# A change to a kernel

A Trainium2 kernel in Tile. Each change is traced through the code before it is run; then its result is given, and at the end why.

## The reference

~~~python
import jax, jax.numpy as jnp
from jax import lax
import numpy as np
D_MODEL = 2048
BATCH = 1
SEQ = 512
DEPTH = 1
PLE_DIM = 256
MIX_WIDTH = D_MODEL
HG_KEY = 128
HG_VAL = 128
HG_WIDTH = MIX_WIDTH // 2
HG_HEADS = HG_WIDTH // HG_KEY
ATT_HEAD_DIM = 128
ATT_WIDTH = MIX_WIDTH - HG_WIDTH
ATT_HEADS = ATT_WIDTH // ATT_HEAD_DIM
DILATED_BRANCHES = ((128, 1), (512, 4), (2048, 16))
ATT_BLOCK = 128
CHUNK = 64
D_FF = 5632
CONV_WIDTH = 3
EPS = 1e-6
IN_SIZES = (HG_WIDTH, HG_WIDTH, HG_WIDTH, HG_WIDTH, ATT_WIDTH, ATT_WIDTH, ATT_WIDTH)
IN_COLS = sum(IN_SIZES)
kernel_name = 'hymba_style_hgrn2_dilated_attn_trunk'
def rms_norm(x, w):
    x32 = x.astype(jnp.float32)
    y = x32 * lax.rsqrt(jnp.mean(x32 * x32, axis=-1, keepdims=True) + EPS)
    return (y * w.astype(jnp.float32)).astype(x.dtype)
def hgrn2_mixer(q_raw, f_raw, i_raw, g_raw, lb, norm_w):
    B, S, _ = q_raw.shape
    f32 = jnp.float32
    q = jax.nn.silu(q_raw.astype(f32)).reshape(B, S, HG_HEADS, HG_KEY)
    lbh = lb.astype(f32).reshape(HG_HEADS, HG_KEY)
    f = lbh + (1.0 - lbh) * jax.nn.sigmoid(f_raw.astype(f32).reshape(B, S, HG_HEADS, HG_KEY))
    k = 1.0 - f
    logf = jnp.log(f)
    v = i_raw.astype(f32).reshape(B, S, HG_HEADS, HG_VAL)
    n_chunks = S // CHUNK
    def to_chunks(t):
        return t.reshape(B, n_chunks, CHUNK, HG_HEADS, t.shape[-1]).transpose(1, 0, 3, 2, 4)
    qc, kc, vc = to_chunks(q), to_chunks(k), to_chunks(v)
    bc = jnp.cumsum(to_chunks(logf), axis=3)
    causal = jnp.tril(jnp.ones((CHUNK, CHUNK), dtype=bool))
    def step(state, xs):
        qt, kt, vt, bt = xs
        inter = jnp.einsum('bhck,bhkv->bhcv', qt * jnp.exp(bt), state)
        rel = bt[:, :, :, None, :] - bt[:, :, None, :, :]
        decay = jnp.exp(jnp.where(causal[:, :, None], rel, -jnp.inf))
        scores = jnp.einsum('bhtk,bhsk,bhtsk->bhts', qt, kt, decay)
        intra = jnp.einsum('bhts,bhsv->bhtv', scores, vt)
        b_last = bt[:, :, -1, :]
        new_state = jnp.exp(b_last)[..., None] * state + jnp.einsum(
            'bhsk,bhsv->bhkv', kt * jnp.exp(b_last[:, :, None, :] - bt), vt)
        return new_state, inter + intra
    s0 = jnp.zeros((B, HG_HEADS, HG_KEY, HG_VAL), f32)
    _, oc = lax.scan(step, s0, (qc, kc, vc, bc))
    o = oc.transpose(1, 0, 3, 2, 4).reshape(B, S, HG_HEADS, HG_VAL)
    o = o * lax.rsqrt(jnp.mean(o * o, axis=-1, keepdims=True) + EPS)
    o = o.reshape(B, S, HG_WIDTH) * norm_w.astype(f32) * jax.nn.silu(g_raw.astype(f32))
    return o.astype(q_raw.dtype)
def dilated_branch(q, k, v, window, dilation):
    B, Sp, H, E = q.shape
    span = window // dilation
    nb = Sp // dilation // ATT_BLOCK
    def to_blocks(t):
        return t.reshape(B, nb, ATT_BLOCK, dilation, H, E).transpose(0, 3, 4, 1, 2, 5)
    def with_prev(t):
        prev = jnp.pad(t[:, :, :, :-1], ((0, 0), (0, 0), (0, 0), (1, 0), (0, 0), (0, 0)))
        return jnp.concatenate([prev, t], axis=4)
    qb = to_blocks(q)
    kw, vw = with_prev(to_blocks(k)), with_prev(to_blocks(v))
    s = jnp.einsum('brhnqe,brhnke->brhnqk', qb, kw) * (E ** -0.5)
    qi = jnp.arange(ATT_BLOCK)[:, None]
    kj = jnp.arange(2 * ATT_BLOCK)[None, :]
    dist = ATT_BLOCK + qi - kj
    blk = jnp.arange(nb)[:, None, None]
    valid = (dist >= 0) & (dist <= span) & ((blk > 0) | (kj >= ATT_BLOCK)[None])
    s = jnp.where(valid, s, -jnp.inf)
    lse = jax.nn.logsumexp(s, axis=-1)
    o = jnp.einsum('brhnqk,brhnke->brhnqe', jnp.exp(s - lse[..., None]), vw)
    o = o.transpose(0, 3, 4, 1, 2, 5).reshape(B, Sp, H, E)
    lse = lse.transpose(0, 3, 4, 1, 2).reshape(B, Sp, H)
    return o, lse
def dilated_attention_mixer(q_raw, k_raw, v_raw):
    B, S, _ = q_raw.shape
    unit = ATT_BLOCK * max(d for _, d in DILATED_BRANCHES)
    Sp = -(-S // unit) * unit
    def prep(t):
        t = t.astype(jnp.float32).reshape(B, S, ATT_HEADS, ATT_HEAD_DIM)
        return jnp.pad(t, ((0, 0), (0, Sp - S), (0, 0), (0, 0)))
    q, k, v = prep(q_raw), prep(k_raw), prep(v_raw)
    branches = [dilated_branch(q, k, v, w, d) for w, d in DILATED_BRANCHES]
    outs = jnp.stack([o for o, _ in branches])
    lses = jnp.stack([l for _, l in branches])
    wts = jax.nn.softmax(lses, axis=0)
    o = jnp.einsum('nbsh,nbshe->bshe', wts, outs)[:, :S]
    return o.reshape(B, S, ATT_WIDTH).astype(q_raw.dtype)
def conv_gated_mlp(u, w_up, conv_w, conv_b, w_down):
    S = u.shape[1]
    up = u @ w_up
    pad = jnp.pad(up, ((0, 0), (CONV_WIDTH - 1, 0), (0, 0)))
    up = conv_b + sum(pad[:, j:j + S] * conv_w[j] for j in range(CONV_WIDTH))
    gate, val = jnp.split(up, 2, axis=-1)
    return (jax.nn.gelu(gate, approximate=True) * val) @ w_down
def setup_inputs(seed: int = 0) -> dict:
    key = jax.random.key(seed)
    ks = jax.random.split(key, 20)
    f32 = jnp.float32
    def nrm(k, shape, scale):
        return jax.random.normal(k, shape, f32) * scale
    def gain(k, shape):
        return 1.0 + 0.05 * jax.random.normal(k, shape, f32)
    L = DEPTH
    return {
        'x': nrm(ks[0], (BATCH, SEQ, D_MODEL), 1.0),
        'p': nrm(ks[1], (DEPTH, BATCH, SEQ, PLE_DIM), 1.0),
        'ln_mix_pre': gain(ks[2], (L, D_MODEL)),
        'w_in': nrm(ks[3], (L, D_MODEL, IN_COLS), D_MODEL ** -0.5),
        'lb_logits': nrm(ks[4], (L, HG_WIDTH), 0.1),
        'hgrn_norm': gain(ks[5], (L, HG_WIDTH)),
        'w_out': nrm(ks[6], (L, MIX_WIDTH, D_MODEL), MIX_WIDTH ** -0.5),
        'ln_mix_post': gain(ks[7], (L, D_MODEL)),
        'ln_ffn_pre': gain(ks[8], (L, D_MODEL)),
        'w_up': nrm(ks[9], (L, D_MODEL, 2 * D_FF), D_MODEL ** -0.5),
        'conv_w': nrm(ks[10], (L, CONV_WIDTH, 2 * D_FF), CONV_WIDTH ** -0.5),
        'conv_b': nrm(ks[11], (L, 2 * D_FF), 0.02),
        'w_down': nrm(ks[12], (L, D_FF, D_MODEL), D_FF ** -0.5),
        'ln_ffn_post': gain(ks[13], (L, D_MODEL)),
        'w_pe': nrm(ks[14], (L, PLE_DIM, D_MODEL), PLE_DIM ** -0.5),
        'w_pg': nrm(ks[15], (L, D_MODEL, D_MODEL), D_MODEL ** -0.5),
    }
def reference(x, p, ln_mix_pre, w_in, lb_logits, hgrn_norm, w_out, ln_mix_post,
              ln_ffn_pre, w_up, conv_w, conv_b, w_down, ln_ffn_post, w_pe, w_pg):
    lb_all = jnp.cumsum(jax.nn.softmax(lb_logits.astype(jnp.float32), axis=0), axis=0)
    lb_all = lb_all - lb_all[0]
    split_at = [int(c) for c in np.cumsum(IN_SIZES)[:-1]]
    h = x
    for l in range(DEPTH):
        u = rms_norm(h, ln_mix_pre[l])
        hq, hf, hi, hg, aq, ak, av = jnp.split(u @ w_in[l], split_at, axis=-1)
        o_rec = hgrn2_mixer(hq, hf, hi, hg, lb_all[l], hgrn_norm[l])
        o_att = dilated_attention_mixer(aq, ak, av)
        mixed = jnp.concatenate([o_rec, o_att], axis=-1) @ w_out[l]
        h = h + rms_norm(mixed, ln_mix_post[l])
        y = conv_gated_mlp(rms_norm(h, ln_ffn_pre[l]), w_up[l], conv_w[l], conv_b[l], w_down[l])
        h = h + rms_norm(y, ln_ffn_post[l])
        h = h + (p[l] @ w_pe[l]) * jax.nn.sigmoid(h @ w_pg[l])
    return h
_drawn_inputs = setup_inputs
def setup_inputs(seed=0):
    import zlib
    import numpy as np
    out = dict(_drawn_inputs(seed))
    spreads = {}
    factors = {'conv_b': 3.571}
    for name, (base, spread) in spreads.items():
        noise = np.random.default_rng([zlib.crc32(name.encode()), seed]).standard_normal(out[name].shape)
        drawn = base * np.exp(spread * noise) if base else spread * noise
        out[name] = __import__('jax').numpy.asarray(drawn.astype(out[name].dtype))
    for name, factor in factors.items():
        out[name] = (out[name] * factor).astype(out[name].dtype)
    return out
~~~

## The kernel

This version passes the check below. Parts that the changes do not touch are left out, as marked.

~~~python
from contextlib import ExitStack
import numpy as np
import concourse.bass as bass
import concourse.tile as tile
from concourse import mybir
from concourse.masks import make_identity
from concourse._compat import with_exitstack
F32 = mybir.dt.float32
F32R = mybir.dt.float32r
BF16 = mybir.dt.bfloat16
I32 = mybir.dt.int32
AF = mybir.ActivationFunctionType
ALU = mybir.AluOpType
PSUM = bass.MemoryType.PSUM
P = 128
S = 512
D = 2048
TT = S // P
KB = D // P
DFF = 5632
NFB = DFF // P
HG = 8
AH = 8
CH = 64
EPS = 1e-6
SCALE = P ** -0.5
# ... lines 27 to 46 left out
    return np.stack(out, axis=1).astype(np.int32)
@with_exitstack
def trunk(ctx, tc, x, p, ln_mix_pre, w_in, lb_logits, hgrn_norm, w_out, ln_mix_post,
# ... lines 50 to 54 left out
    const = ctx.enter_context(tc.tile_pool(name="const", bufs=1))
    rawp = ctx.enter_context(tc.tile_pool(name="rawp", bufs=2))
    splitp = ctx.enter_context(tc.tile_pool(name="splitp", bufs=4))
    slots = ctx.enter_context(tc.tile_pool(name="slots", bufs=1))
    mix_dram = tc.dram_tile([HG + AH, P, S], F32, name="mix_dram")
    h_dram = tc.dram_tile([S, D], F32, name="h_dram")
    ident = const.tile([P, P], F32, name="ident")
    make_identity(nc, ident)
    neg_half = const.tile([P, TT], F32, name="neg_half")
    nc.gpsimd.memset(neg_half, -0.5)
    def power(dst, ss, n, count):
        nc.gpsimd.tensor_scalar(ss, ss, 1.0 / count, EPS, op0=ALU.mult, op1=ALU.add)
# ... lines 67 to 75 stand in the diff
            lo = splitp.tile([P, step, ncol], F32R, tag="lo", name=f"lo_{name}_{k0}")
            with tc.high_priority(PRI_W):
# ... lines 78 to 85 stand in the diff
                for b in range(nblk):
# ... lines 87 to 96 stand in the diff
        for u in range(nkb // unit):
            for k0, step, hi, lo in weight_unit(w, r0 + u * unit * P, c0, unit, S, f"{name}_{u}"):
                for t, cols in enumerate(toks):
                    for i in range(step):
                        kb = u * unit + k0 + i
                        ah, al = act(kb)
                        nc.tensor.matmul(ps[t], ah[:, cols], hi[:, i, :], start=kb == 0, stop=False)
                        nc.tensor.matmul(ps[t], ah[:, cols], lo[:, i, :], start=False, stop=False)
                        nc.tensor.matmul(ps[t], al[:, cols], hi[:, i, :], start=False, stop=kb == nkb - 1)
        return ps
    def slot_view(tiles, per):
        return lambda kb: (tiles[kb // per][:, kb % per, 0, :], tiles[kb // per][:, kb % per, 1, :])
    full = [slice(t * P, (t + 1) * P) for t in range(TT)]
    half = [slice(0, P), slice(P, 2 * P)]
# ... lines 111 to 120 stand in the diff
    oml_c = const.tile([P, HG], F32, name="oml_c")
    norm_c = const.tile([P, HG], F32, name="norm_c")
    zeros = const.tile([P, S], BF16, name="zeros")
    nc.gpsimd.memset(zeros, 0.0)
    ones = const.tile([P, 1], F32, name="ones")
    nc.gpsimd.memset(ones, 1.0)
    with tc.tile_pool(name="pre", bufs=2) as pre:
        ln_b = pre.tile([P, D], F32, bufs=1, name="ln_b")
# ... lines 129 to 155 stand in the diff
        nc.vector.tensor_copy(lg, hps[:, :HG])
        dl = pre.tile([P, HG], F32, bufs=1, name="dl")
        nc.vector.tensor_tensor(dl, lg, lg, op=ALU.subtract)
        nc.scalar.activation(dl, dl, AF.Exp)
        inv = pre.tile([P, HG], F32, bufs=1, name="inv")
        nc.vector.reciprocal(inv, dl)
        nc.vector.tensor_tensor(dl, dl, inv, op=ALU.mult)
        nc.vector.tensor_tensor(lb_c, dl, dl, op=ALU.subtract)
# ... lines 164 to 178 stand in the diff
        nc.gpsimd.memset(reset.rearrange("p (c k) -> p c k", k=CH)[:, :, 0:1], 0.0)
# ... lines 180 to 186 stand in the diff
                with tc.high_priority(PRI_E):
                    nc.scalar.copy(v.rearrange("p a b -> p (a b)"), ps[t])
# ... lines 189 to 195 stand in the diff
                with tc.high_priority(PRI_E):
                    sg = hg.tile([P, S], F32, tag="sg", bufs=3, name=f"qs{pr}_{j}")
                    nc.scalar.activation(sg, ps[j], AF.Sigmoid)
                    nc.vector.tensor_tensor(q, ps[j], sg, op=ALU.mult)
# ... lines 200 to 206 stand in the diff
                g = hg.tile([P, S], F32, tag="g", bufs=3, name=f"g{pr}_{j}")
                with tc.high_priority(PRI_E):
                    sg = hg.tile([P, S], F32, tag="sg", bufs=3, name=f"gs{pr}_{j}")
                    nc.scalar.activation(sg, ps[j], AF.Sigmoid)
                    nc.vector.scalar_tensor_tensor(g, ps[j], norm_c[:, hh : hh + 1], sg, op0=ALU.mult, op1=ALU.mult)
# ... lines 212 to 218 stand in the diff
                k = hg.tile([P, S], F32, tag="k", bufs=3, name=f"k{pr}_{j}")
                b = hg.tile([P, S], F32, tag="b", bufs=3, name=f"b{pr}_{j}")
                with tc.high_priority(PRI_E):
                    f = hg.tile([P, S], F32, tag="sg", bufs=3, name=f"fs{pr}_{j}")
                    nc.scalar.activation(f, ps[j], AF.Sigmoid)
                    nc.vector.tensor_scalar(f, f, oml_c[:, hh : hh + 1], lb_c[:, hh : hh + 1], op0=ALU.mult, op1=ALU.add)
# ... lines 225 to 230 left out
        def mix(hh, q, k, b, g, vs):
            n = f"m{hh}"
            hl = hh % 4
            chunks = lambda ap: ap.rearrange("p (c k) -> p c k", k=CH)
# ... lines 235 to 241 stand in the diff
            diag = sc[:, 0:13:4, :]
            dsb = hg.tile([P, TT], F32, tag="dsb", name=f"{n}_dsb")
            nc.vector.tensor_copy(dsb, dps[:, :TT])
            nc.vector.tensor_tensor(
                diag, ident.unsqueeze(1).to_broadcast([P, TT, P]), dsb.unsqueeze(2).to_broadcast([P, TT, P]), op=ALU.mult
            )
            for li, h in enumerate(LEVELS):
                d = hg.tile([P, 2, S], F32, tag="d", bufs=2, name=f"{n}_d{h}")
                if h == 2:
# ... lines 251 to 253 left out
                    dk = d[:, 1, :].rearrange("p (a e) -> p a e", e=4)
                    nc.vector.tensor_tensor(dq, bv, ref, op=ALU.subtract)
                    nc.vector.tensor_scalar(d[:, 1, :], d[:, 0, :], -1.0, None, op0=ALU.mult)
# ... lines 257 to 263 stand in the diff
                        diag, lmask[:, li, :].unsqueeze(1).to_broadcast([P, TT, P]), sps
                    )
                    continue
# ... lines 267 to 270 left out
                zl, zr = sp(z)[:, :, 0, :], sp(z)[:, :, 1, :]
                nc.vector.tensor_tensor(zl, ref, bl, op=ALU.subtract)
                nc.vector.tensor_tensor(zr, br, ref, op=ALU.subtract)
# ... lines 274 to 280 stand in the diff
                        start=True, stop=True,
                    )
                nc.vector.copy_predicated(
# ... lines 284 to 292 left out
            nc.vector.tensor_tensor(
                chunks(e[:, 1, :]), bc[:, :, CH - 1 : CH].to_broadcast([P, S // CH, CH]), bc, op=ALU.subtract
            )
            nc.scalar.activation(e[:, 0, :], b, AF.Exp)
            nc.scalar.activation(e[:, 1, :], e[:, 1, :], AF.Exp)
            nc.scalar.activation(ec, bc[:, :, CH - 1], AF.Exp)
# ... lines 299 to 305 stand in the diff
                    ke[:, t * P : t * P + CH], qe[:, t * P + CH : (t + 1) * P], start=True, stop=True,
                )
            nc.vector.tensor_copy(diag[0:CH, :, CH:P], xps[0:CH, 0:2, :].rearrange("p a (b c) -> p (a b) c", c=CH))
            odd = lambda ap: ap.rearrange("p (a e k) -> p a e k", e=2, k=CH)[:, :, 1, :]
            even = lambda ap: ap.rearrange("p (a e k) -> p a e k", e=2, k=CH)[:, :, 0, :]
            ecv = ec.rearrange("p (a e) -> p a e", e=2)
            nc.vector.tensor_tensor(odd(qe), odd(qe), ecv[:, :, 0:1].to_broadcast([P, TT, CH]), op=ALU.mult)
            nc.vector.tensor_tensor(even(ke), even(ke), ecv[:, :, 1:2].to_broadcast([P, TT, CH]), op=ALU.mult)
            nc.tensor.matmul(xps[:, 2, :], ke[:, full[0]], qe[:, full[1]], start=True, stop=True)
            nc.tensor.matmul(xps[:, 3, :], ke[:, full[2]], qe[:, full[3]], start=True, stop=True)
# ... lines 316 to 327 stand in the diff
                    nc.tensor.matmul(
                        ops[:, t, :], sc[:, 4 * s + t - s, :], vs[s][:, hl, :],
                        start=False, stop=s == t, skip_group_check=True,
                    )
            ss = hg.tile([P, TT], F32, tag="ss", name=f"{n}_ss")
            rs = hg.tile([P, TT], F32, tag="rs", name=f"{n}_rs")
            on = hg.tile([P, TT, P], F32, tag="on", bufs=2, name=f"{n}_on")
            for t in range(TT):
                nc.scalar.activation(on[:, t, :], ops[:, t, :], AF.Square, accum_out=ss[:, t : t + 1])
# ... lines 337 to 353 stand in the diff
                mix(pr * 2 + j, qs[j], fs[j][0], fs[j][1], gs[j], vs)
# ... lines 355 to 365 stand in the diff
                with tc.high_priority(PRI_E):
# ... lines 367 to 453 stand in the diff
                t = th * 2 + j
                st = wo.tile([P, 8], F32, tag="st", bufs=4, name=f"st{th}_{j}")
                nc.vector.tensor_reduce(st[:, 0:1], sq[j][:, 0:4], axis=mybir.AxisListType.X, op=ALU.add)
                power(st[:, 1:2], st[:, 0:1], 1, D)
# ... lines 458 to 465 left out
                nc.vector.tensor_reduce(st[:, 2:3], sq[j][:, 4:8], axis=mybir.AxisListType.X, op=ALU.add)
                power(st[:, 3:4], st[:, 2:3], 1, D)
                for n in range(4):
                    nn = slice(n * 512, (n + 1) * 512)
                    u2 = wo.tile([P, S], F32, tag="u2", name=f"u2{t}_{n}")
# ... lines 471 to 477 stand in the diff
    u2_act = slot_view(u2T, 4)
# ... lines 479 to 487 stand in the diff
            col = lambda j: conv_c[:, j, c : c + 1]
            nc.scalar.activation(t, ps, AF.Identity, bias=col(3), scale=col(2))
# ... lines 490 to 497 stand in the diff
                    t = conv(ps[j], pr * 2 + j, f"cg{pr}_{j}")
                    g = ml.tile([P, S], F32, tag="gate", bufs=4, name=f"gate{pr}_{j}")
                    nc.scalar.activation(g, t, AF.Gelu_apprx_tanh)
# ... lines 501 to 507 stand in the diff
            for j in range(2):
                with tc.high_priority(PRI_E):
                    t = conv(ps[j], NFB + pr * 2 + j, f"cv{pr}_{j}")
                    nc.vector.tensor_tensor(t, t, gates[j], op=ALU.mult)
                    b = (pr % 2) * 2 + j
                    split_to(gT[g][:, b, 0, :], gT[g][:, b, 1, :], t)
        def accumulate(ps, t, n, g):
            nn = slice(n * 512, (n + 1) * 512)
            with tc.high_priority(PRI_E):
                if g == 0:
                    nc.scalar.copy(yacc[:, t, nn], ps)
                else:
                    nc.vector.tensor_tensor(yacc[:, t, nn], yacc[:, t, nn], ps, op=ALU.add)
# ... lines 521 to 562 stand in the diff
                junk = fin.tile([P, S], F32, tag="junk", bufs=1, name=f"fj{t}_{n}")
                nc.scalar.activation(junk, yacc[:, t, nn], AF.Square, accum_out=st[:, n : n + 1])
            nc.vector.tensor_reduce(st[:, 4:5], st[:, 0:4], axis=mybir.AxisListType.X, op=ALU.add)
            power(st[:, 5:6], st[:, 4:5], 1, D)
            for n in range(4):
                nn = slice(n * 512, (n + 1) * 512)
                hp = fin.tile([P, S], F32, tag="hp", name=f"hp{t}_{n}")
# ... lines 570 to 590 stand in the diff
                        sg = fin.tile([P, S], F32, tag="sg", name=f"sg{t}_{n}")
                        nc.scalar.activation(sg, pg[j], AF.Sigmoid)
                        nc.vector.tensor_tensor(sg, sg, pe[j], op=ALU.mult)
                        nc.vector.tensor_tensor(sg, sg, yacc[:, t, nn], op=ALU.add)
# ... lines 595 to 599 left out
def kernel(**inputs):
# ... lines 601 to 605 left out
    for name in _INS + list(consts):
        a = np.ascontiguousarray(inputs[name] if name in inputs else consts[name])
        arrays[f"in_{name}"] = a
        args.append(nc.dram_tensor(f"in_{name}", a.shape, mybir.dt.from_np(a.dtype), kind="ExternalInput").ap())
    args.append(nc.dram_tensor("out_0", (1, S, D), F32, kind="ExternalOutput").ap())
# ... lines 611 to 614 left out
~~~

## The check

Each version is built for the chip and then run in the instruction-level simulator with its race detector on. The run must end, and the outputs must be finite and agree with the reference within bounds. A version can fail by a data race, a semaphore race, a deadlock, NaN or inf, wrong values, a read of memory that it has not written, or a refusal by the build. The simulator fills memory that was never written with NaN and refuses most reads of bytes that still belong to an earlier tile. Tile gives a tile its slot at its first write; tiles of one tag take their slots in the order in which the code first writes them, while other ready work may be reordered; a deadlock over slots is found when the kernel is built. The race detector takes semaphore waits and drains, with what follows from them, as order. Queue order serves between TensorE's matmuls and transposes, except in the row-tile case below; on another engine it does not order a compute instruction's write after an earlier compute instruction's read, whatever the distance. It also counts as data races, when nothing orders them, two engines on one PSUM bank and 32-partition quadrant, reads included; two matmuls from different row tiles of one tiling mode into one bank and quadrant; and two Pool instructions in which different Q7 cores both read or both write the same 16 partitions, the cores being counted from each operand's start partition. A wait on an engine's compute instruction covers its earlier compute instructions. Most reads of SBUF or PSUM bytes last written under another tensor's name are refused, padding included.

## Change 1, to the kernel above

~~~diff
--- before.py
+++ after.py
@@ -67,9 +67,15 @@
         nc.gpsimd.tensor_tensor(dst, ss, neg_half[:, :n], op=ALU.pow)
     def act_slot(tag, name, tokens=S):
         return slots.tile([P, D // tokens, 2, tokens], F32R, tag=tag, name=name)
-    def weight_unit(w, r0, c0, nk, ncol, name):
+    loaded = {}
+    def load_unit(w, r0, c0, nk, ncol, name):
         raw = rawp.tile([P, nk, ncol], F32, tag="raw", name=f"raw_{name}")
         nc.sync.dma_start(raw, w[r0 : r0 + nk * P, c0 : c0 + ncol].rearrange("(k p) n -> p k n", p=P))
+        loaded[name] = raw
+    def weight_unit(w, r0, c0, nk, ncol, name):
+        if name not in loaded:
+            load_unit(w, r0, c0, nk, ncol, name)
+        raw = loaded.pop(name)
         step = max(1, nk // 2)
         for k0 in range(0, nk, step):
             hi = splitp.tile([P, step, ncol], F32R, tag="hi", name=f"hi_{name}_{k0}")
@@ -78,8 +84,9 @@
                 nc.scalar.copy(hi, raw[:, k0 : k0 + step, :])
                 nc.vector.tensor_tensor(lo, raw[:, k0 : k0 + step, :], hi.bitcast(F32), op=ALU.subtract)
             yield k0, step, hi, lo
-    def project_cols(w, c0, nblk, act, pool, name):
-        ps = [pool.tile([P, S], F32, tag="acc", name=f"ps_{name}_{b}") for b in range(nblk)]
+    def project_cols(w, c0, nblk, act, pool, name, tok=slice(0, S), ps=None):
+        if ps is None:
+            ps = [pool.tile([P, S], F32, tag="acc", name=f"ps_{name}_{b}") for b in range(nblk)]
         nk = 16 // nblk
         for u in range(KB // nk):
             for k0, step, hi, lo in weight_unit(w, u * nk * P, c0, nk, nblk * P, f"{name}_{u}"):
@@ -87,10 +94,11 @@
                     cols = slice(b * P, (b + 1) * P)
                     for i in range(step):
                         kb = u * nk + k0 + i
-                        ah, al = act(kb)
-                        nc.tensor.matmul(ps[b], hi[:, i, cols], ah, start=kb == 0, stop=False)
-                        nc.tensor.matmul(ps[b], hi[:, i, cols], al, start=False, stop=False)
-                        nc.tensor.matmul(ps[b], lo[:, i, cols], ah, start=False, stop=kb == KB - 1)
+                        ah, al = (a[:, tok] for a in act(kb))
+                        o = ps[b][:, tok]
+                        nc.tensor.matmul(o, hi[:, i, cols], ah, start=kb == 0, stop=False)
+                        nc.tensor.matmul(o, hi[:, i, cols], al, start=False, stop=False)
+                        nc.tensor.matmul(o, lo[:, i, cols], ah, start=False, stop=kb == KB - 1)
         return ps
     def project_rows(w, r0, c0, nkb, act, toks, pool, name, tag="acc", unit=4):
         ps = [pool.tile([P, S], F32, tag=tag, name=f"ps_{name}_{t}") for t in range(len(toks))]
@@ -111,10 +119,11 @@
     def split_to(hi_out, lo_out, src):
         nc.scalar.copy(hi_out, src)
         nc.vector.tensor_tensor(lo_out, src, hi_out.bitcast(F32), op=ALU.subtract)
+    C_Q, C_F, C_I, C_G = 0, 1024, 2048, 3072
+    C_AQ, C_AK, C_AV = 4096, 5120, 6144
     uT = [act_slot(f"A{i}", f"uT{i}") for i in range(4)]
-    mixer = ctx.enter_context(ExitStack())
-    acc1 = mixer.enter_context(tc.tile_pool(name="acc1", bufs=4, space=PSUM))
-    aux1 = mixer.enter_context(tc.tile_pool(name="aux1", bufs=4, space=PSUM))
+    acc = ctx.enter_context(tc.tile_pool(name="acc", bufs=4, space=PSUM))
+    aux = ctx.enter_context(tc.tile_pool(name="aux", bufs=4, space=PSUM))
     cols_c = const.tile([P, 4 * 2 * NFB], F32, name="cols_c")
     conv_c = cols_c.rearrange("p (j c) -> p j c", j=4)
     lb_c = const.tile([P, HG], F32, name="lb_c")
@@ -129,27 +138,50 @@
         xts = []
         for t in range(TT):
             xt = pre.tile([P, D], F32, tag="xt", bufs=4, name=f"xt{t}")
-            nc.sync.dma_start(xt, x[0, t * P : (t + 1) * P, :])
+            for c in range(0, D, D if t else S):
+                w = D if t else S
+                nc.sync.dma_start(xt[:, c : c + w], x[0, t * P : (t + 1) * P, c : c + w])
             xts.append(xt)
             if t == 0:
                 nc.sync.dma_start(ln_b, ln_mix_pre[0:1, :].partition_broadcast(P))
+            if t < 2:
+                load_unit(w_in[0], t * S, C_I, 4, S, f"hi0_{t}")
         for t in range(TT):
             xs = pre.tile([P, D], F32, tag="xs", name=f"xs{t}")
             ss = pre.tile([P, 1], F32, tag="ss", name=f"ss{t}")
             rs = pre.tile([P, 1], F32, tag="rs", name=f"rs{t}")
-            nc.scalar.activation(xs, xts[t], AF.Square, accum_out=ss)
+            if t == 0:
+                s4 = pre.tile([P, 4], F32, bufs=1, name="s4")
+                for g in range(4):
+                    gg = slice(g * S, (g + 1) * S)
+                    nc.scalar.activation(xs[:, gg], xts[t][:, gg], AF.Square, accum_out=s4[:, g : g + 1])
+                nc.vector.tensor_reduce(ss, s4, axis=mybir.AxisListType.X, op=ALU.add)
+            else:
+                nc.scalar.activation(xs, xts[t], AF.Square, accum_out=ss)
+            ahead = 3 if t else 0
+            xl = [None] * 4
+            for g in range(ahead):
+                gg = slice(g * S, (g + 1) * S)
+                xl[g] = pre.tile([P, S], F32, tag="xl", bufs=6, name=f"xl{t}_{g}")
+                nc.gpsimd.tensor_tensor(xl[g], xts[t][:, gg], ln_b[:, gg], op=ALU.mult)
             power(rs, ss, 1, D)
-            nc.vector.scalar_tensor_tensor(xs, xts[t], rs[:, 0:1], ln_b, op0=ALU.mult, op1=ALU.mult)
             for g in range(4):
-                ps = aux1.tile([P, 4, P], F32, tag="aux", name=f"xtr{t}_{g}")
+                gg = slice(g * S, (g + 1) * S)
+                if g < ahead:
+                    nc.vector.tensor_scalar(xs[:, gg], xl[g], rs[:, 0:1], None, op0=ALU.mult)
+                else:
+                    nc.vector.scalar_tensor_tensor(
+                        xs[:, gg], xts[t][:, gg], rs[:, 0:1], ln_b[:, gg], op0=ALU.mult, op1=ALU.mult
+                    )
+                ps = aux.tile([P, 4, P], F32, tag="aux", name=f"xtr{t}_{g}")
                 for i in range(4):
                     kb = g * 4 + i
                     nc.tensor.transpose(ps[:, i, :], xs[:, kb * P : (kb + 1) * P], ident)
                 split_to(uT[g][:, :, 0, full[t]], uT[g][:, :, 1, full[t]], ps)
         hrow = pre.tile([2 * HG, P], F32, bufs=1, name="hrow")
-        nc.sync.dma_start(hrow[0:HG, :], lb_logits.rearrange("a (h k) -> (a h) k", k=P))
-        nc.sync.dma_start(hrow[HG : 2 * HG, :], hgrn_norm.rearrange("a (h k) -> (a h) k", k=P))
-        hps = aux1.tile([P, S], F32, tag="aux", name="hps")
+        nc.gpsimd.dma_start(hrow[0:HG, :], lb_logits.rearrange("a (h k) -> (a h) k", k=P))
+        nc.gpsimd.dma_start(hrow[HG : 2 * HG, :], hgrn_norm.rearrange("a (h k) -> (a h) k", k=P))
+        hps = aux.tile([P, S], F32, tag="aux", name="hps")
         nc.tensor.transpose(hps[:, : 2 * HG], hrow, ident[: 2 * HG, : 2 * HG])
         nc.vector.tensor_copy(norm_c, hps[:, HG : 2 * HG])
         lg = pre.tile([P, HG], F32, bufs=1, name="lg")
@@ -164,15 +196,13 @@
         nc.vector.tensor_scalar(oml_c, lb_c, -1.0, 1.0, op0=ALU.mult, op1=ALU.add)
         crow = pre.tile([2 * NFB, 4, P], F32, bufs=1, name="crow")
         for j in range(3):
-            nc.sync.dma_start(crow[:, j, :], conv_w[0, j, :].rearrange("(c k) -> c k", k=P))
-        nc.sync.dma_start(crow[:, 3, :], conv_b[0, :].rearrange("(c k) -> c k", k=P))
-        cps = aux1.tile([P, 4, 2 * NFB], F32, tag="aux", name="cps")
+            nc.gpsimd.dma_start(crow[:, j, :], conv_w[0, j, :].rearrange("(c k) -> c k", k=P))
+        nc.gpsimd.dma_start(crow[:, 3, :], conv_b[0, :].rearrange("(c k) -> c k", k=P))
+        cps = aux.tile([P, 4, 2 * NFB], F32, tag="aux", name="cps")
         for j in range(4):
             nc.tensor.transpose(cps[:, j, :], crow[:, j, :], ident[: 2 * NFB, : 2 * NFB])
         nc.vector.tensor_copy(conv_c, cps)
     u_act = slot_view(uT, 4)
-    C_Q, C_F, C_I, C_G = 0, 1024, 2048, 3072
-    C_AQ, C_AK, C_AV = 4096, 5120, 6144
     with tc.tile_pool(name="hg", bufs=2) as hg:
         reset = hg.tile([P, S], F32, bufs=1, name="reset")
         nc.gpsimd.memset(reset, 1.0)
@@ -180,7 +210,7 @@
         lmask = hg.tile([P, len(LEVELS), P], I32, bufs=1, name="lmask")
         nc.sync.dma_start(lmask, c_level)
         def evac_v(grp):
-            ps = project_rows(w_in[0], 0, C_I + grp * 512, KB, u_act, full, acc1, f"hi{grp}")
+            ps = project_rows(w_in[0], 0, C_I + grp * 512, KB, u_act, full, acc, f"hi{grp}")
             vs = []
             for t in range(TT):
                 v = hg.tile([P, 4, P], F32, tag="v", bufs=8, name=f"hv{grp}_{t}")
@@ -189,7 +219,7 @@
                 vs.append(v)
             return vs
         def evac_q(pr):
-            ps = project_cols(w_in[0], C_Q + pr * 256, 2, u_act, acc1, f"hq{pr}")
+            ps = project_cols(w_in[0], C_Q + pr * 256, 2, u_act, acc, f"hq{pr}")
             res = []
             for j in range(2):
                 q = hg.tile([P, S], F32, tag="q", bufs=3, name=f"q{pr}_{j}")
@@ -200,7 +230,7 @@
                 res.append(q)
             return res
         def evac_g(pr):
-            ps = project_cols(w_in[0], C_G + pr * 256, 2, u_act, acc1, f"hg{pr}")
+            ps = project_cols(w_in[0], C_G + pr * 256, 2, u_act, acc, f"hg{pr}")
             res = []
             for j in range(2):
                 hh = pr * 2 + j
@@ -212,7 +242,7 @@
                 res.append(g)
             return res
         def evac_f(pr):
-            ps = project_cols(w_in[0], C_F + pr * 256, 2, u_act, acc1, f"hf{pr}")
+            ps = project_cols(w_in[0], C_F + pr * 256, 2, u_act, acc, f"hf{pr}")
             res = []
             for j in range(2):
                 hh = pr * 2 + j
@@ -235,7 +265,7 @@
             tiles = lambda ap: ap.rearrange("p (a t) -> p a t", t=P)
             qk = hg.tile([P, S], F32, tag="qk", bufs=1, name=f"{n}_qk")
             nc.gpsimd.tensor_tensor(qk, q, k, op=ALU.mult)
-            dps = aux1.tile([P, S], F32, tag="aux", name=f"{n}_dps")
+            dps = aux.tile([P, S], F32, tag="aux", name=f"{n}_dps")
             for t in range(TT):
                 nc.tensor.matmul(dps[:, t : t + 1], qk[:, full[t]], ones, start=True, stop=True)
             sc = hg.tile([P, 13, P], F32, tag="sc", bufs=2, name=f"{n}_sc")
@@ -257,7 +287,7 @@
                     nc.scalar.activation(d, d, AF.Exp)
                     nc.vector.tensor_tensor(d[:, 0, :], d[:, 0, :], q, op=ALU.mult)
                     nc.vector.tensor_tensor(d[:, 1, :], d[:, 1, :], k, op=ALU.mult)
-                    sps = aux1.tile([P, TT, P], F32, tag="aux", name=f"{n}_s{h}")
+                    sps = aux.tile([P, TT, P], F32, tag="aux", name=f"{n}_s{h}")
                     for t in range(TT):
                         nc.tensor.matmul(sps[:, t, :], d[:, 1, full[t]], d[:, 0, full[t]], start=True, stop=True)
                     nc.vector.copy_predicated(
@@ -274,7 +304,7 @@
                 nc.scalar.activation(z, z, AF.Exp)
                 nc.vector.tensor_tensor(zl, zl, sp(k)[:, :, 0, :], op=ALU.mult)
                 nc.vector.tensor_tensor(zr, zr, sp(q)[:, :, 1, :], op=ALU.mult)
-                sps = aux1.tile([P, TT, CH], F32, tag="aux", name=f"{n}_s{h}")
+                sps = aux.tile([P, TT, CH], F32, tag="aux", name=f"{n}_s{h}")
                 for t in range(TT):
                     nc.tensor.matmul(
                         sps[:, t, :].rearrange("p (a h) -> p a h", h=h), z[:, full[t]], sp(z[:, full[t]])[:, :, 1, :],
@@ -299,7 +329,7 @@
             qe, ke = e[:, 0, :], e[:, 1, :]
             nc.vector.tensor_tensor(qe, qe, q, op=ALU.mult)
             nc.vector.tensor_tensor(ke, ke, k, op=ALU.mult)
-            xps = aux1.tile([P, TT, P], F32, tag="aux", name=f"{n}_x")
+            xps = aux.tile([P, TT, P], F32, tag="aux", name=f"{n}_x")
             for t in range(TT):
                 nc.tensor.matmul(
                     xps[0:CH, t // 2, (t % 2) * CH : (t % 2 + 1) * CH],
@@ -316,12 +346,13 @@
             nc.scalar.copy(sc[:, 1:10:8, :], xps[:, 2:4, :])
             nc.vector.tensor_scalar(ke[:, full[0]], ke[:, full[0]], ec[:, 2:3], ec[:, 3:4], op0=ALU.mult, op1=ALU.mult)
             nc.vector.tensor_scalar(qe[:, full[3]], qe[:, full[3]], ec[:, 4:5], ec[:, 5:6], op0=ALU.mult, op1=ALU.mult)
-            yps = aux1.tile([P, TT, P], F32, tag="aux", name=f"{n}_y")
+            yps = aux.tile([P, TT, P], F32, tag="aux", name=f"{n}_y")
             nc.tensor.matmul(yps[:, 0:2, :], ke[:, full[0]], qe[:, 2 * P : 4 * P], start=True, stop=True)
             nc.tensor.matmul(yps[:, 2:4, :], ke[:, full[1]], qe[:, 2 * P : 4 * P], start=True, stop=True)
             nc.scalar.copy(sc[:, 2:4, :], yps[:, 0:2, :])
             nc.scalar.copy(sc[:, 5:7, :], yps[:, 2:4, :])
-            ops = aux1.tile([P, TT, P], F32, tag="aux", name=f"{n}_o")
+            flush()
+            ops = aux.tile([P, TT, P], F32, tag="aux", name=f"{n}_o")
             nc.tensor.matmul(ops.rearrange("p a b -> p (a b)"), zeros[:, :P], zeros, start=True, stop=True)
             for t in range(TT):
                 for s in range(t + 1):
@@ -337,17 +368,26 @@
             power(rs, ss, TT, P)
             for t in range(TT):
                 nc.vector.tensor_scalar(on[:, t, :], ops[:, t, :], rs[:, t : t + 1], None, op0=ALU.mult)
-            tps = aux1.tile([P, TT, P], F32, tag="aux", name=f"{n}_t")
+            pending.append((hh, on, g))
+        def flush():
+            if not pending:
+                return
+            hh, on, g = pending.pop()
+            n = f"m{hh}"
+            tps = aux.tile([P, TT, P], F32, tag="aux", name=f"{n}_t")
             for t in range(TT):
                 nc.tensor.transpose(tps[:, t, :], on[:, t, :], ident)
             og = hg.tile([P, S], F32, tag="og", bufs=2, name=f"{n}_og")
             nc.vector.tensor_tensor(og, tps.rearrange("p a b -> p (a b)"), g, op=ALU.mult)
             nc.gpsimd.dma_start(mix_dram[hh], og)
         vs = None
+        pending = []
         for pr in range(HG // 2):
             if pr % 2 == 0:
                 vs = evac_v(pr // 2)
+                flush()
             qs = evac_q(pr)
+            flush()
             fs = evac_f(pr)
             gs = evac_g(pr)
             for j in range(2):
@@ -355,11 +395,12 @@
     slots_b = ctx.enter_context(tc.tile_pool(name="slots_b", bufs=1))
     def b_slot(i, name, tokens=S):
         return slots_b.tile([P, D // tokens, 2, tokens], F32R, tag=f"B{i}", name=name)
+    mst = ctx.enter_context(tc.tile_pool(name="mst", bufs=2))
     with tc.tile_pool(name="at", bufs=2) as at:
         dmask = at.tile([P, S], F32, bufs=1, name="dmask")
         nc.sync.dma_start(dmask, c_dist)
         def evac_plain(c0, nm, tag):
-            ps = project_cols(w_in[0], c0, 2, u_act, acc1, nm)
+            ps = project_cols(w_in[0], c0, 2, u_act, acc, nm)
             res = []
             for j in range(2):
                 r = at.tile([P, S], F32, tag=tag, bufs=3, name=f"{nm}_{j}")
@@ -367,87 +408,98 @@
                     nc.scalar.copy(r, ps[j])
                 res.append(r)
             return res
-        def attend(ah, q, k, vs):
-            n = f"a{ah}"
-            hl = ah % 4
-            pT = at.tile([P, TT, S], F32, tag="pT", bufs=1, name=f"{n}_pT")
+        def attend(heads, qs, ks, vs, direct):
+            pTs = [at.tile([P, 13, P], F32, tag="pT", bufs=2, name=f"a{h}_pT") for h in heads]
             for t in range(TT):
                 w = (t + 1) * P
-                sps = aux1.tile([P, S], F32, tag="aux", name=f"{n}_s{t}")
-                nc.tensor.matmul(sps[:, :w], q[:, full[t]], k[:, :w], start=True, stop=True)
-                sm = at.tile([P, S], F32, tag="sm", name=f"{n}_sm{t}")
-                st = at.tile([P, 4], F32, tag="st", bufs=4, name=f"{n}_st{t}")
-                nc.vector.tensor_tensor_reduce(
-                    out=sm[:, :w], in0=sps[:, :w], in1=dmask[:, S - w :], scale=1.0, scalar=-3e38,
-                    op0=ALU.add, op1=ALU.max, accum_out=st[:, 0:1],
-                )
-                nc.vector.tensor_scalar(st[:, 1:2], st[:, 0:1], -SCALE, None, op0=ALU.mult)
-                nc.scalar.activation(sm[:, :w], sm[:, :w], AF.Exp, bias=st[:, 1:2], scale=SCALE, accum_out=st[:, 2:3])
-                nc.vector.reciprocal(st[:, 3:4], st[:, 2:3])
-                nc.vector.tensor_scalar(sm[:, :w], sm[:, :w], st[:, 3:4], None, op0=ALU.mult)
-                tps = aux1.tile([P, TT, P], F32, tag="aux", name=f"{n}_t{t}")
-                for s in range(t + 1):
-                    nc.tensor.transpose(tps[:, s, :], sm[:, full[s]], ident)
-                nc.vector.tensor_copy(pT[:, : t + 1, full[t]], tps[:, : t + 1, :])
-            ops = aux1.tile([P, S], F32, tag="aux", name=f"{n}_o")
-            for s in range(TT):
-                nc.tensor.matmul(
-                    ops[:, s * P :], vs[s][:, hl, :], pT[:, s, s * P :], start=s == 0, stop=s == TT - 1,
-                    skip_group_check=True,
-                )
-            og = at.tile([P, S], F32, tag="og", name=f"{n}_og")
-            nc.scalar.copy(og, ops)
-            nc.gpsimd.dma_start(mix_dram[HG + ah], og)
+                for h, q, k, pT in zip(heads, qs, ks, pTs):
+                    n = f"a{h}"
+                    sps = aux.tile([P, S], F32, tag="aux", name=f"{n}_s{t}")
+                    nc.tensor.matmul(sps[:, :w], q[:, full[t]], k[:, :w], start=True, stop=True)
+                    sm = at.tile([P, S], F32, tag="sm", bufs=4, name=f"{n}_sm{t}")
+                    st = at.tile([P, 4], F32, tag="st", bufs=8, name=f"{n}_st{t}")
+                    nc.vector.tensor_tensor_reduce(
+                        out=sm[:, :w], in0=sps[:, :w], in1=dmask[:, S - w :], scale=1.0, scalar=-3e38,
+                        op0=ALU.add, op1=ALU.max, accum_out=st[:, 0:1],
+                    )
+                    nc.vector.tensor_scalar(st[:, 1:2], st[:, 0:1], -SCALE, None, op0=ALU.mult)
+                    nc.scalar.activation(
+                        sm[:, :w], sm[:, :w], AF.Exp, bias=st[:, 1:2], scale=SCALE, accum_out=st[:, 2:3]
+                    )
+                    nc.vector.reciprocal(st[:, 3:4], st[:, 2:3])
+                    nc.vector.tensor_scalar(sm[:, :w], sm[:, :w], st[:, 3:4], None, op0=ALU.mult)
+                    tps = aux.tile([P, TT, P], F32, tag="aux", name=f"{n}_t{t}")
+                    for s in range(t + 1):
+                        nc.tensor.transpose(tps[:, s, :], sm[:, full[s]], ident)
+                    nc.vector.tensor_copy(pT[:, t : 4 * t + 1 : 3, :], tps[:, : t + 1, :])
+            for h, pT in zip(heads, pTs):
+                n = f"a{h}"
+                ops = aux.tile([P, S], F32, tag="aux", name=f"{n}_o")
+                for s in range(TT):
+                    nc.tensor.matmul(
+                        ops[:, s * P :], vs[s][:, h % 4, :], pT[:, 4 * s : 3 * s + 4, :], start=s == 0,
+                        stop=s == TT - 1, skip_group_check=True,
+                    )
+                if direct:
+                    for th in range(2):
+                        d = mixT[th][1][:, HG - AH + h, :, :]
+                        split_to(d[:, 0, :], d[:, 1, :], ops[:, th * 256 : (th + 1) * 256])
+                else:
+                    og = at.tile([P, S], F32, tag="og", bufs=1, name=f"{n}_og")
+                    nc.scalar.copy(og, ops)
+                    nc.gpsimd.dma_start(mix_dram[HG + h], og)
+        mixT = [[b_slot(i, f"mT0_{i}", 256) for i in range(2)], None]
         vs = None
         for pr in range(AH // 2):
             if pr % 2 == 0:
-                ps = project_rows(w_in[0], 0, C_AV + (pr // 2) * 512, KB, u_act, full, acc1, f"av{pr}")
+                ps = project_rows(w_in[0], 0, C_AV + (pr // 2) * 512, KB, u_act, full, acc, f"av{pr}")
                 vs = []
                 for t in range(TT):
-                    v = at.tile([P, 4, P], F32, tag="v", bufs=6, name=f"av{pr}_{t}")
+                    v = at.tile([P, 4, P], F32, tag="v", bufs=5, name=f"av{pr}_{t}")
                     with tc.high_priority(PRI_E):
                         nc.scalar.copy(v.rearrange("p a b -> p (a b)"), ps[t])
                     vs.append(v)
             qs = evac_plain(C_AQ + pr * 256, f"aq{pr}", "q")
             ks = evac_plain(C_AK + pr * 256, f"ak{pr}", "k")
-            for j in range(2):
-                attend(pr * 2 + j, qs[j], ks[j], vs)
-    mixer.close()
-    with tc.tile_pool(name="wo", bufs=2) as wo, tc.tile_pool(name="acc2", bufs=6, space=PSUM) as acc2, tc.tile_pool(
-        name="aux2", bufs=2, space=PSUM
-    ) as aux2:
+            last = pr == AH // 2 - 1
+            if last:
+                mixT[1] = [act_slot(f"A{i}", f"mT1_{i}", 256) for i in range(2)]
+            attend([pr * 2, pr * 2 + 1], qs, ks, vs, last)
+    with tc.tile_pool(name="wo", bufs=2) as wo:
         lnp_b = wo.tile([P, D], F32, bufs=1, name="lnp_b")
         nc.sync.dma_start(lnp_b, ln_mix_post[0:1, :].partition_broadcast(P))
         lnf_b = wo.tile([P, D], F32, bufs=1, name="lnf_b")
         nc.sync.dma_start(lnf_b, ln_ffn_pre[0:1, :].partition_broadcast(P))
         def load_mix(th, tiles):
-            for c in range(4):
-                st = wo.tile([P, 4, 2 * P], F32, tag="mst", name=f"mst{th}_{c}")
+            for c in range(7):
+                st = mst.tile([P, 2, 2 * P], F32, tag="mst", name=f"mst{th}_{c}")
                 nc.sync.dma_start(
-                    st, mix_dram[c * 4 : (c + 1) * 4, :, th * 256 : (th + 1) * 256].rearrange("h p t -> p h t")
+                    st, mix_dram[c * 2 : (c + 1) * 2, :, th * 256 : (th + 1) * 256].rearrange("h p t -> p h t")
                 )
-                d = tiles[c // 2]
-                r = slice((c % 2) * 4, (c % 2) * 4 + 4)
+                d = tiles[c // 4]
+                r = slice((c % 4) * 2, (c % 4) * 2 + 2)
                 split_to(d[:, r, 0, :], d[:, r, 1, :], st)
-        mixT = [
-            [b_slot(i, f"mT0_{i}", 256) for i in range(2)],
-            [act_slot(f"A{i}", f"mT1_{i}", 256) for i in range(2)],
-        ]
         load_mix(0, mixT[0])
         load_mix(1, mixT[1])
         u2T = []
+        early = {}
         for th in range(2):
             m_act = slot_view(mixT[th], 8)
             y = [wo.tile([P, D], F32, tag="y", name=f"y{th}_{j}") for j in range(2)]
             sq = [wo.tile([P, 8], F32, tag="sq", bufs=4, name=f"sq{th}_{j}") for j in range(2)]
             for n in range(4):
                 nn = slice(n * 512, (n + 1) * 512)
-                ps = project_rows(w_out[0], 0, n * 512, KB, m_act, half, acc2, f"wo{th}_{n}")
+                ps = project_rows(w_out[0], 0, n * 512, KB, m_act, half, acc, f"wo{th}_{n}")
                 for j in range(2):
                     with tc.high_priority(PRI_E):
                         junk = wo.tile([P, S], F32, tag="junk", bufs=1, name=f"jk{th}_{n}_{j}")
                         nc.scalar.activation(junk, ps[j], AF.Square, accum_out=sq[j][:, n : n + 1])
                         nc.vector.tensor_tensor(y[j][:, nn], ps[j], lnp_b[:, nn], op=ALU.mult)
+            if th == 1:
+                for c0 in (0, DFF):
+                    early[c0] = project_cols(
+                        w_up[0], c0, 2, slot_view(u2T, 4), acc, f"ue{c0}", tok=slice(0, 2 * P)
+                    )
             if th == 0:
                 u2T = [act_slot("A2", "u2T0"), act_slot("A3", "u2T1"), b_slot(0, "u2T2"), b_slot(1, "u2T3")]
             for j in range(2):
@@ -471,7 +523,7 @@
                     nc.vector.scalar_tensor_tensor(
                         u2, y[j][:, nn], st[:, 3:4], lnf_b[:, nn], op0=ALU.mult, op1=ALU.mult
                     )
-                    ps = aux2.tile([P, 4, P], F32, tag="aux", name=f"u2t{t}_{n}")
+                    ps = aux.tile([P, 4, P], F32, tag="aux", name=f"u2t{t}_{n}")
                     for i in range(4):
                         nc.tensor.transpose(ps[:, i, :], u2[:, full[i]], ident)
                     split_to(u2T[n][:, :, 0, full[t]], u2T[n][:, :, 1, full[t]], ps)
@@ -479,9 +531,7 @@
     ytail = ctx.enter_context(tc.tile_pool(name="ytail", bufs=1))
     yacc = ytail.tile([P, TT, D], F32, name="yacc")
     NG = NFB // 4
-    with tc.tile_pool(name="ml", bufs=3) as ml, tc.tile_pool(name="acc3", bufs=4, space=PSUM) as acc3, tc.tile_pool(
-        name="acc4", bufs=4, space=PSUM
-    ) as acc4:
+    with tc.tile_pool(name="ml", bufs=3) as ml:
         gT = {}
         def conv(ps, c, nm):
             t = ml.tile([P, S], F32, tag="cv", bufs=4, name=nm)
@@ -490,8 +540,12 @@
             nc.vector.scalar_tensor_tensor(t[:, 1:], ps[:, : S - 1], col(1), t[:, 1:], op0=ALU.mult, op1=ALU.add)
             nc.vector.scalar_tensor_tensor(t[:, 2:], ps[:, : S - 2], col(0), t[:, 2:], op0=ALU.mult, op1=ALU.add)
             return t
+        def up(c0, pr, name):
+            if pr:
+                return project_cols(w_up[0], c0 + pr * 256, 2, u2_act, acc, name)
+            return project_cols(w_up[0], c0, 2, u2_act, acc, name, tok=slice(2 * P, S), ps=early[c0])
         def up_gate(pr):
-            ps = project_cols(w_up[0], pr * 256, 2, u2_act, acc3, f"ug{pr}")
+            ps = up(0, pr, f"ug{pr}")
             gates = []
             for j in range(2):
                 with tc.high_priority(PRI_E):
@@ -501,7 +555,7 @@
                 gates.append(g)
             return gates
         def up_val(pr, gates):
-            ps = project_cols(w_up[0], DFF + pr * 256, 2, u2_act, acc3, f"uv{pr}")
+            ps = up(DFF, pr, f"uv{pr}")
             g = pr // 2
             if pr % 2 == 0:
                 gT[g] = act_slot(f"A{g % 2}", f"gT{g}")
@@ -521,42 +575,28 @@
         def down(g):
             for n in range(4):
                 ps = project_rows(
-                    w_down[0], g * 512, n * 512, 4, slot_view([gT[g]], 4), full, acc4, f"dn{g}_{n}"
+                    w_down[0], g * 512, n * 512, 4, slot_view([gT[g]], 4), full, aux, f"dn{g}_{n}", tag="aux"
                 )
                 for t in range(TT):
                     accumulate(ps[t], t, n, g)
         for pr in range(NFB // 2):
             gates = up_gate(pr)
-            if pr % 2 == 0 and pr >= 2:
+            if pr % 2 == 0 and 2 <= pr < NFB // 2 - 2:
                 down(pr // 2 - 1)
             up_val(pr, gates)
         for th in range(2):
-            for n in range(4):
-                ps = project_rows(
-                    w_down[0], (NG - 1) * 512, n * 512, 4, slot_view([gT[NG - 1]], 4),
-                    full[th * 2 : th * 2 + 2], acc4, f"dl{th}_{n}",
-                )
-                for j in range(2):
-                    accumulate(ps[j], th * 2 + j, n, NG - 1)
-    with tc.tile_pool(name="fin", bufs=2) as fin, tc.tile_pool(name="accg", bufs=4, space=PSUM) as accg, tc.tile_pool(
-        name="acce", bufs=2, space=PSUM
-    ) as acce, tc.tile_pool(name="aux5", bufs=2, space=PSUM) as aux5:
+            for g in (NG - 2, NG - 1):
+                for n in range(4):
+                    ps = project_rows(
+                        w_down[0], g * 512, n * 512, 4, slot_view([gT[g]], 4),
+                        full[th * 2 : th * 2 + 2], aux, f"dl{th}_{g}_{n}", tag="aux",
+                    )
+                    for j in range(2):
+                        accumulate(ps[j], th * 2 + j, n, g)
+    with tc.tile_pool(name="fin", bufs=2) as fin:
         lno_b = fin.tile([P, D], F32, bufs=1, name="lno_b")
         nc.sync.dma_start(lno_b, ln_ffn_post[0:1, :].partition_broadcast(P))
-        pT = act_slot("A1", "pT")
-        for t in range(TT):
-            pt = fin.tile([P, 256], F32, tag="pt", name=f"pt{t}")
-            nc.sync.dma_start(pt, p[0, 0, t * P : (t + 1) * P, :])
-            ps = aux5.tile([P, 4, P], F32, tag="aux", name=f"ptr{t}")
-            for i in range(2):
-                nc.tensor.transpose(ps[:, i, :], pt[:, full[i]], ident)
-            split_to(pT[:, 0:2, 0, full[t]], pT[:, 0:2, 1, full[t]], ps[:, 0:2, :])
-        p_act = slot_view([pT], 4)
-        h2T = [
-            [act_slot("A2", "h2T0_0", 256), act_slot("A3", "h2T0_1", 256)],
-            [b_slot(0, "h2T1_0", 256), b_slot(1, "h2T1_1", 256)],
-        ]
-        for t in range(TT):
+        def finish(t):
             st = fin.tile([P, 8], F32, tag="st", name=f"fst{t}")
             for n in range(4):
                 nn = slice(n * 512, (n + 1) * 512)
@@ -570,21 +610,38 @@
                 nc.sync.dma_start(hp, h_dram[t * P : (t + 1) * P, nn])
                 yv = yacc[:, t, nn]
                 nc.vector.scalar_tensor_tensor(yv, yv, st[:, 5:6], lno_b[:, nn], op0=ALU.mult, op1=ALU.mult)
-                nc.vector.tensor_tensor(yv, yv, hp, op=ALU.add)
-                ps = aux5.tile([P, 4, P], F32, tag="aux", name=f"h2t{t}_{n}")
+                nc.gpsimd.tensor_tensor(yv, yv, hp, op=ALU.add)
+                ps = aux.tile([P, 4, P], F32, tag="aux", name=f"h2t{t}_{n}")
                 for i in range(4):
                     nc.tensor.transpose(ps[:, i, :], yacc[:, t, n * 512 + i * P : n * 512 + (i + 1) * P], ident)
                 d = h2T[t // 2][n // 2]
                 r = slice((n % 2) * 4, (n % 2) * 4 + 4)
                 split_to(d[:, r, 0, half[t % 2]], d[:, r, 1, half[t % 2]], ps)
+        h2T = [
+            [act_slot("A2", "h2T0_0", 256), act_slot("A3", "h2T0_1", 256)],
+            [b_slot(0, "h2T1_0", 256), b_slot(1, "h2T1_1", 256)],
+        ]
+        finish(0)
+        finish(1)
+        pT = act_slot("A1", "pT")
+        for t in range(TT):
+            pt = fin.tile([P, 256], F32, tag="pt", name=f"pt{t}")
+            nc.sync.dma_start(pt, p[0, 0, t * P : (t + 1) * P, :])
+            ps = aux.tile([P, 4, P], F32, tag="aux", name=f"ptr{t}")
+            for i in range(2):
+                nc.tensor.transpose(ps[:, i, :], pt[:, full[i]], ident)
+            split_to(pT[:, 0:2, 0, full[t]], pT[:, 0:2, 1, full[t]], ps[:, 0:2, :])
+        p_act = slot_view([pT], 4)
         for th in range(2):
             h_act = slot_view(h2T[th], 8)
             for n in range(4):
+                if th == 0 and n in (1, 2):
+                    finish(n + 1)
                 nn = slice(n * 512, (n + 1) * 512)
+                pg = project_rows(w_pg[0], 0, n * 512, KB, h_act, half, acc, f"pg{th}_{n}")
                 pe = project_rows(
-                    w_pe[0], 0, n * 512, 2, p_act, full[th * 2 : th * 2 + 2], acce, f"pe{th}_{n}", tag="pe", unit=2
+                    w_pe[0], 0, n * 512, 2, p_act, full[th * 2 : th * 2 + 2], aux, f"pe{th}_{n}", tag="aux", unit=2
                 )
-                pg = project_rows(w_pg[0], 0, n * 512, KB, h_act, half, accg, f"pg{th}_{n}")
                 for j in range(2):
                     t = th * 2 + j
                     with tc.high_priority(PRI_E):
~~~

### Trace

1. The hunks in the diff's order.
 - `load_unit`/`loaded`: the raw load is split from the hi/lo split (tag raw, 2 buffers).
 - `project_cols` gains `tok` and `ps`, with matmuls on `ps[b][:, tok]`.
 - PSUM becomes `acc` and `aux`, 4 slots each, for the whole kernel.
 - The preamble has a chunked first x load, two preloaded raw units, `s4`, `xl` on Pool, and row loads moved to the Pool queue.
 - HGRN: the transpose, gate product and store of each head move to `flush()`, fed by `pending`.
 - Attention runs two heads together with packed `pT` of 13 blocks; the last pair writes `mixT` directly.
 - `load_mix` has 7 chunks of 2 heads, through pool `mst`.
 - Early up-projection covers the first 256 tokens; `up` does the rest.
 - `down` is deferred for the last two groups.
 - The tail has `finish(t)`, a Pool add, and the pe matmuls on tag aux.

2. Do the preloaded units match their use? `load_unit(w_in[0], t * S, C_I, 4, S, f"hi0_{t}")` runs for t=0,1. `evac_v(0)` calls `project_rows` with name hi0, so its units are hi0_0 at row 0 and hi0_1 at row 512 (u=1: 4*128), column C_I+0, nk=4. Both match and fill exactly the 2 raw slots. hi0_2 takes the first slot after the hi0_0 splits. No other weight user lies between, so no slot cycle forms.

3. Does the first tile's chunking cover it? c = 0, 512, 1024, 1536 with w=512. For t=1 the range has one step of 2048. `s4` columns 0..3 are all written before `tensor_reduce`. For t>0, g=0..2 read `xl[g]` (6 slots, 3 live per t), while g=3 takes the direct form. Each `xs` chunk is written before its transposes. The Pool operands are SBUF only, so they are legal.

4. PSUM: do the pools fit? Every acc tile is at most one bank (2 KiB), and so is every aux tile: `cps` is 4*88*4 = 1408 bytes. 4+4 = 8 banks.

5. Packed `pT`: t=0 writes block 0; t=1 writes 1,4; t=2 writes 2,5,8; t=3 writes 3,6,9,12, that is t+3s. The reader for s takes `4 * s : 3 * s + 4`: s=0 gives 0..3, s=1 gives 4..6, s=2 gives 8..9, s=3 gives 12. Each equals t+3s for t=s..3, and blocks 7, 10, 11 are never read. The output widths 512, 384, 256, 128 agree. The first matmul covers all 512 columns, so later groups accumulate onto set bits.

6. SBUF in the `at` phase: raw 16, split 32, slots 64, slots_b 32, const about 3.0 and mst 4 give about 151.0 KiB. `at` adds dmask 2, q 6, k 6, v 10, pT 13, sm 8, og 2 and small st, about 47.2. The total is near 198.3 against roughly 208 KiB usable, so it fits.

7. Direct heads: `d = mixT[th][1][:, HG - AH + h, :, :]` for h=6,7 gives index 6,7 of tile 1, so kb 14 and 15. `load_mix` covers c=0..6: c=3 is tile 0 rows 6:8, c=6 is tile 1 rows 4:6 (kb 12,13). All 16 blocks are written. The A1 slot is first written in the last `attend`, after the traced last readers of uT, so its release can arrive. B1 has no earlier tile.

8. Who writes the 14 heads that `load_mix` reads from `mix_dram`? Heads 8..13 come from `attend` with `direct` false (pr 0..2). Heads 0..7 come only from `nc.gpsimd.dma_start(mix_dram[hh], og)` in `flush()`. The calls to it are in `mix` before `ops`, after `evac_v`, and after `evac_q`.

9. Trips by hand. pr=0: pending is empty at both loop flushes; mix(0) appends head 0; mix(1) flushes 0, appends 1. pr=1: the flush after `evac_q(1)` writes head 1; mix(2) appends 2; mix(3) flushes 2, appends 3. pr=2: the flush after `evac_v` writes 3. pr=3: the flush after `evac_q(3)` writes 5; mix(6) appends 6; mix(7) flushes 6, then `pending.append((hh, on, g))` with hh=7.

10. Does anything flush head 7? The HGRN hunk ends at `for j in range(2):`, new line 393. Line 394 is the `mix(...)` call, and the next hunk starts at new line 395 with `slots_b = ...`. The printed offset of 40 leaves just that one line between them. The attention code, `wo` and the rest never call `flush()`. Hence no instruction writes `mix_dram[7]`.

11. The read follows on every schedule: `load_mix(0, ...)` at c=3 issues a DMA from `mix_dram[6:8, :, 0:256]`, and head 7 is half of it. Those DRAM bytes were never written. If only carried along, their NaN fill would pass through `split_to` and all `w_out` sums, but the read itself comes first.

12. Remaining places. `early` holds 4 acc banks, gate and value; `up_gate(0)` and `up_val(0)` finish and drain them before another acc use needs them, while the transposes use aux. The second half's start=True clears bits over the whole bank, but the Trainium skill's PSUM page says data stays and only bits clear, so the finished columns 0..255 survive. Columns 0..255 of u2T are written by th=0 before the early matmuls.

13. Deferred `down`: NG=11, gT[9] on A1 and gT[10] on A0. down(8) is traced at pr=18 and frees A0 before pr=20. The final loop uses groups 9 and 10, then pT takes A1. `finish(2)` and `finish(3)` write h2T[1] before th=1. No cycle shows.

14. Weighing: the geometry, slots and spaces examined close. The certain fault is head 7's missing flush, met at the fourth chunk of the first `load_mix`. The forecast is a read of never-written DRAM; NaN in the output would be its second face.

Verdict before the run: it reads memory that it has not written, or goes out of bounds (chance of passing: 3 in 100).

### Result

The version produced NaN or inf.

~~~text
NonfiniteError: mix_dram_69 has 32768 nan elements, 50%
~~~

## Trying a fix

Steps 9, 10 and 11 found this fault. The message's `mix_dram_69` with 32768 NaN elements, 50%, is the fourth chunk's 2*128*256 elements, half of them head 7. A repair needs one `flush()` after the last `mix`, while `hg` is open.

~~~diff
--- before.py
+++ after.py
@@ -393,4 +393,5 @@
             for j in range(2):
                 mix(pr * 2 + j, qs[j], fs[j][0], fs[j][1], gs[j], vs)
+        flush()
     slots_b = ctx.enter_context(tc.tile_pool(name="slots_b", bufs=1))
     def b_slot(i, name, tokens=S):
~~~

The added call empties `pending` after head 7, so all 14 blocks that `load_mix` reads get a writer, and the deferral stays. It takes one more `aux` slot and one more `og` tile of existing tags, so no space total grows. The remaining risk is a fault behind the stopping point: `mixT` direct writes, the split early up-projection in one bank, or the reordered tail. Those were traced without a finding. Chance of passing: 90 in 100.

The patched version passed the check.

The patched version passed, so the build, the race detector and the comparison with the reference now go through with all heads written; it was not run on a chip. The patch cures the fault. The flushes of the other seven heads stay deferred as the change set them. A second place would be at the end of `mix` for the last head. The other hunks passed only together.

## Why change 1 failed

The deciding rule is the check's own: never-written memory holds NaN, and non-finite values fail once a DMA such as `load_mix`'s reads them. The missing write comes from the code. Before the change every `mix` ended with its own transpose, gate product and store, so no head depended on a later call.

A chip would be harmed too (not run). Head 7 would come from whatever DRAM held, and `w_out` would mix it into every output column.

The trace in hindsight. The forecast was right in cause: steps 8 to 10 decided it by running `pending` through the `pr` trips, and step 11 named the reading slice. The failure is reported as NaN found in `mix_dram`, the same event as the unwritten read of step 14. Step 10 used the hunk offsets to show that one line stands between the hunks, and the kernel's listing prints it. The patched version settles the doubts on `pT` packing, the early half-bank matmuls, the preloaded units, space and slots for the check, not for the chip. The trace named no second fault.

To carry over. When a change defers the last stage of a loop body into a pending list that is emptied one trip later, run the final trip by hand and find the call that empties the list before the first reader of its results.
